# A change to a kernel

A Trainium2 kernel in raw Bass. Each change is traced through the code before it is run; then its result is given, and at the end why.

## The inputs

From the reference program:

~~~python
D_MODEL = 1024
BATCH = 1
SEQ = 512
DEPTH = 2
MEM_LEN = 256
N_MIXERS = 3
HEAD_DIM = 64
N_MIX_HEADS = 12
MIX_WIDTH = N_MIX_HEADS * HEAD_DIM
N_MEM_HEADS = 4
MEM_WIDTH = N_MEM_HEADS * HEAD_DIM
OUT_WIDTH = MIX_WIDTH + MEM_WIDTH
Q_BLOCK = 128
MLA_Q_RANK = 256
MLA_KV_RANK = 128
MLA_NOPE_DIM = 64
MLA_ROPE_DIM = 32
MLA_QK_DIM = MLA_NOPE_DIM + MLA_ROPE_DIM
MLA_V_DIM = 64
ROPE_THETA = 10000.0
MOBA_BLOCK = 256
MOBA_TOPK = 3
D_FF = 2816
CONV_WIDTH = 3
EPS = 1e-6
POS_OFFSET_MAX = 1024
FOX_IN = 3 * MIX_WIDTH + N_MIX_HEADS + MEM_WIDTH
MLA_IN = MLA_Q_RANK + MLA_KV_RANK + MLA_ROPE_DIM + MEM_WIDTH
MOBA_IN = 3 * MIX_WIDTH + MEM_WIDTH
DEPTH_2 = 1
ATTN_WIDTH = D_MODEL // 2
N_Q_HEADS = ATTN_WIDTH // HEAD_DIM
N_KV_HEADS = N_Q_HEADS // 4
Q_PER_KV = N_Q_HEADS // N_KV_HEADS
WINDOW = 128
BLOCK = 128
CONV_CH = D_MODEL // 4
CONV_WIDTH_2 = 31
MEM_WIDTH_2 = D_MODEL // 4
N_MEM_HEADS_2 = MEM_WIDTH_2 // HEAD_DIM
MIX_WIDTH_2 = ATTN_WIDTH + CONV_CH + MEM_WIDTH_2
def setup_inputs(seed=0):
    out = dict(first_inputs(seed))
    for name, value in second_inputs(seed + 1).items():
        if name != "x":
            out[name + "_2"] = value
    return out
def setup_inputs(seed=0):
    import zlib
    import numpy as np
    out = dict(_drawn_inputs(seed))
    spreads = {}
    factors = {'mem_norm': 8.0,
     'mem_q_gain': 8.0,
     'mem_k_gain': 8.0,
     'fox_q_gain': 4.802,
     'fox_k_gain': 4.248,
     'mla_qa_norm': 8.0,
     'mla_kva_norm': 5.012,
     'mla_q_gain': 8.0,
     'mla_k_gain': 8.0,
     'ffn_conv_b': 5.217,
     'g_ffn1_2': 3.58,
     'g_mix_2': 3.976,
     'g_q_2': 8.0,
     'g_k_2': 8.0,
     'sinks_2': 200.0,
     'b_dw_2': 33.816,
     'g_conv_ln_2': 30.685,
     'b_conv_ln_2': 64.0,
     'g_mem_2': 8.0,
     'g_mq_2': 8.0,
     'g_mk_2': 8.0,
     'g_ffn2_2': 3.858}
    for name, (base, spread) in spreads.items():
        noise = np.random.default_rng([zlib.crc32(name.encode()), seed]).standard_normal(out[name].shape)
        drawn = base * np.exp(spread * noise) if base else spread * noise
        out[name] = jnp.asarray(drawn.astype(out[name].dtype))
    for name, factor in factors.items():
        out[name] = (out[name] * factor).astype(out[name].dtype)
    return out
~~~

## The kernel

This version passes the check below. Parts that the changes do not touch are left out, as marked.

~~~python
from contextlib import ExitStack
import numpy as np
from concourse import mybir
F32 = mybir.dt.float32
F32R = mybir.dt.float32r
BF16 = mybir.dt.bfloat16
I32 = mybir.dt.int32
ALU = mybir.AluOpType
ACT = mybir.ActivationFunctionType
AX = mybir.AxisListType.X
T = 512
MEM = 256
D = 1024
KC = D // 128
FF = 2816
FC = FF // 128
HALF = FC // 2
EPS = 1e-6
NEG = -1.0e30
UT = 8
NRAW = 5
NSPL = 3
AHEAD = 2
TABLES = "natural_log_exp_and_others"
PI = float(np.pi)
C1 = 6.28125
C2 = float(np.float32(int((2 * np.pi - C1) * 2 ** 20) / 2 ** 20))
C3 = float(2 * np.pi - C1 - C2)
def weight_plan():
    t = []
    def out(name, layer, col, rows=8, row0=0):
        for k in range(rows):
            t.append((name, layer, row0 + 128 * k, col))
    def ffn(gate, up, down, layer, off):
        for s in range(2):
            for p in range(HALF):
                c = 128 * (HALF * s + p)
                out(gate, layer, c)
                out(up, layer, off + c)
            for c in range(8):
                out(down, layer, 128 * c, HALF, 128 * HALF * s)
    for name in ("w_mem_kv", "w_mem_kv_2"):
        for c in range(4):
            out(name, 0, 128 * c)
    for c in range(21):
        out("fox", 0, 128 * c)
    for c in range(8):
        out("w_out", 0, 128 * c)
    ffn("ffn_w_up", "ffn_w_up", "ffn_w_down", 0, FF)
    for c in range(6):
        out("mla", 0, 128 * c)
    for c in range(9):
        out("mla_q", 0, 128 * c, 2)
    for c in range(12):
        out("mla_kv", 0, 128 * c, 1)
    for c in range(8):
        out("w_out", 1, 128 * c)
    ffn("ffn_w_up", "ffn_w_up", "ffn_w_down", 1, FF)
    ffn("w_ffn1_gate_2", "w_ffn1_up_2", "w_ffn1_down_2", 0, 0)
    for c in range(12):
        out("w_in_2", 0, 128 * c)
    for c in range(8):
        out("w_out_2", 0, 128 * c)
    ffn("w_ffn2_gate_2", "w_ffn2_up_2", "w_ffn2_down_2", 0, 0)
    return t
PARAMS = [("mix0", 8), ("mix1", 8), ("nf0", 8), ("nf1", 8), ("memn", 8), ("f1", 8), ("mix2", 8), ("memn2", 8),
# ... lines 67 to 70 left out
def param_plan():
    at, n = {}, 0
    for name, k in PARAMS:
        at[name] = n
        n += k
    return at, n
class Queue:
    def __init__(self, sem):
        self.sem, self.ops, self.n, self.seen = sem, [], 0, {}
    def __call__(self, fn, *after, signal=True):
        self.wait(*after)
        self.ops.append((fn, self.sem if signal else None))
        if signal:
            self.n += 1
        return (self.sem, self.n) if signal else None
    def wait(self, *after):
        for a in after:
            if isinstance(a, list):
                self.wait(*a)
            elif a is not None and self.seen.get(a[0], 0) < a[1]:
                self.seen[a[0]] = a[1]
                self.ops.append((None, a))
    def play(self, eng):
        for fn, what in self.ops:
            if fn is None:
                eng.wait_ge(*what)
            else:
                ins = fn(eng)
                if what is not None:
                    ins.then_inc(what, 1)
class Ring:
    def __init__(self, items):
        self.items, self.free, self.at = items, [[] for _ in items], -1
    def take(self):
        self.at = (self.at + 1) % len(self.items)
        return self.at, self.items[self.at], self.free[self.at]
def program(nc, io):
    with ExitStack() as ctx:
        def sb(name, shape, dt=F32):
            return ctx.enter_context(nc.sbuf_tensor(name, shape, dt))
        def sem(name):
            return ctx.enter_context(nc.semaphore(name))
        PA, NPAR = param_plan()
        plan = weight_plan()
        n_units = (len(plan) + UT - 1) // UT
        pe, dve, act, pool, sp = (Queue(sem(n)) for n in ("s_pe", "s_dve", "s_act", "s_pool", "s_sp"))
        s_raw = [sem(f"s_raw{i}") for i in range(NRAW)]
        def dma(dst, src, s, count, *after):
            sp.wait(*after)
            sp.ops.append((lambda e: e.dma_start(dst, src).then_inc(s, 16), None))
            return (s, count)
        XT = sb("XT", [128, KC, T])
        HNh = sb("HNh", [128, KC, T], F32R)
        HNl = sb("HNl", [128, KC, T], F32R)
        RAW = [sb(f"RAW{i}", [128, 128 * UT]) for i in range(NRAW)]
        WH = [sb(f"WH{i}", [128, 128 * UT], F32R) for i in range(NSPL)]
        WL = [sb(f"WL{i}", [128, 128 * UT], F32R) for i in range(NSPL)]
        PAR = sb("PAR", [128, NPAR])
        CONST = sb("CONST", [128, 640])
        IDENT, ONES, BLK, PM, PB = (CONST[:, 128 * i:128 * i + 128] for i in range(5))
        CB = sb("CB", [128, 384], BF16)
        IDB, MCAUS, MPREV = (CB[:, 128 * i:128 * i + 128] for i in range(3))
        EPSC = sb("EPSC", [128, 2])
        ROPE = sb("ROPE", [128, 4, T])
        KMEM = sb("KMEM", [128, 3, 2, MEM])
        VMEM = sb("VMEM", [128, 2, 2, MEM])
        STAT = sb("STAT", [128, 2, 4, 16])
        NSINK = sb("NSINK", [128, 8])
        rs = Ring([sb(f"RS{i}", [128, T]) for i in range(2)])
        sq = Ring([sb(f"SQ{i}", [128, T]) for i in range(2)])
        tmp = Ring([sb(f"TMP{i}", [128, T]) for i in range(3)])
        base = nc.sbuf_base
        mixer = ExitStack()
        def mb(name, shape, dt=F32, stack=mixer):
            return stack.enter_context(nc.sbuf_tensor(name, shape, dt))
        QA = mb("QA", [128, 12, T])
        KA = mb("KA", [128, 12, T])
        VA = mb("VA", [128, 4, 768])
        MQ = mb("MQ", [128, 2, T])
        pp = Ring([mb(f"PP{i}", [128, T]) for i in range(3)])
        pt = Ring([mb(f"PT{i}", [128, T]) for i in range(2)])
        OT = mb("OT", [128, D])
        mixer.close()
        ffn_mem = ExitStack()
        Gh = mb("Gh", [128, HALF, T], F32R, ffn_mem)
        Gl = mb("Gl", [128, HALF, T], F32R, ffn_mem)
        cv = Ring([mb(f"CV{i}", [128, T], F32, ffn_mem) for i in range(4)])
        gf = Ring([mb(f"GF{i}", [128, T], F32, ffn_mem) for i in range(2)])
        ffn_mem.close()
        PS = [ctx.enter_context(nc.psum_tensor(f"PS{i}", [128, T], F32)) for i in range(8)]
        bank_free = [[] for _ in range(8)]
        def par(name, i=0, rows=slice(0, 128), n=1):
            a = PA[name] + i
            return PAR[rows, a:a + n]
        s_par, s_const, s_cb, s_pos, s_x, s_mem = (sem(n) for n in ("s_par", "s_const", "s_cb", "s_pos", "s_x", "s_mem"))
        s_cum, s_out = sem("s_cum"), sem("s_out")
        class Weights:
            def __init__(self):
                self.at = 0
                self.raw_free = {}
                self.used = {}
                self.loaded = -1
                self.ready = {}
            def load_to(self, u):
                while self.loaded < min(u, n_units - 1):
                    self.loaded += 1
                    v = self.loaded
                    dma(RAW[v % NRAW][:, :], io["w"][v], s_raw[v % NRAW], 16 * (v // NRAW + 1),
                        self.raw_free.get(v - NRAW))
            def prepare(self, u):
                if u >= n_units or u in self.ready:
                    return
                r, h, l = RAW[u % NRAW], WH[u % NSPL], WL[u % NSPL]
                landed = (s_raw[u % NRAW], 16 * (u // NRAW + 1))
                a = act(lambda e: e.activation(h[:, :], r[:, :], ACT.Copy), landed, self.used.get(u - NSPL))
                b = dve(lambda e: e.tensor_tensor(l[:, :], r[:, :], h[:, :], ALU.subtract), landed, a,
                        self.used.get(u - NSPL))
                self.raw_free[u] = [a, b]
                self.ready[u] = [a, b]
                self.load_to(u + NRAW)
            def tile(self, key):
                assert plan[self.at] == key, (plan[self.at], key)
                u, j = divmod(self.at, UT)
                if j == 0:
                    for v in range(u, u + AHEAD + 1):
                        self.prepare(v)
                self.at += 1
                last = j == UT - 1 or self.at == len(plan)
                c = slice(128 * j, 128 * j + 128)
                return WH[u % NSPL][:, c], WL[u % NSPL][:, c], self.ready[u], (u if last else None)
        W = Weights()
        tasks = []
        def tick():
            for t in list(tasks):
                try:
                    next(t)
                except StopIteration:
                    tasks.remove(t)
        def start(t):
            tasks.append(t)
        def flush():
            while tasks:
                tick()
        dense_at = [0]
        def dense(name, layer, col, rhs, N=T, row0=0, banks=(0, 1, 2, 3, 4)):
            b = banks[dense_at[0] % len(banks)]
            dense_at[0] += 1
            pe.wait(bank_free[b])
            n = len(rhs)
            for k, (xh, xl, got) in enumerate(rhs):
                wh, wl, ready, last = W.tile((name, layer, row0 + 128 * k, col))
                out = PS[b][:, 0:N]
                pe(lambda e, o=out, a=wh, x=xh, k=k: e.matmul(o, a, x, start=(k == 0), stop=False),
                   ready, got, signal=False)
                pe(lambda e, o=out, a=wh, x=xl: e.matmul(o, a, x, start=False, stop=False), signal=False)
                t = pe(lambda e, o=out, a=wl, x=xh, k=k: e.matmul(o, a, x, start=False, stop=(k == n - 1)),
                       signal=(last is not None or k == n - 1))
                if last is not None:
                    W.used[last] = t
            return b, t
        def split(src, h, l, *after):
            a = act(lambda e: e.activation(h, src, ACT.Copy), *after)
            b = dve(lambda e: e.tensor_tensor(l, src, h, ALU.subtract), a, *after)
            return [a, b]
        def rsqrt(bank, rows, N, scale, done):
            j, R, free = rs.take()
            a = act(lambda e: e.activation(R[rows, 0:N], PS[bank][rows, 0:N], ACT.Ln, bias=EPSC[rows, 0:1],
                                           scale=scale), done, free, t_eps)
            bank_free[bank] = [a]
            a = act(lambda e: e.activation(R[rows, 0:N], R[rows, 0:N], ACT.Exp, scale=-0.5), a)
            return j, R, a
        aux = [0]
        def aux_bank():
            aux[0] += 1
            return 5 + aux[0] % 2
        class ColumnNorm:
            def __init__(self, X, gain, N=T, at=0):
                self.X, self.gain, self.N, self.at0, self.n = X, gain, N, at, 0
                self.fed = []
            def feed(self, c, token):
                N = self.N
                j, S, free = sq.take()
                a = act(lambda e: e.activation(S[:, 0:N], self.X[:, c, 0:N], ACT.Square), token, free)
                self.fed.append(token)
                first, last = self.n == 0, self.n == KC - 1
                self.n += 1
                def later():
                    yield
                    self.token = pe(lambda e: e.matmul(PS[7][:, 0:N], ONES, S[:, 0:N], start=first, stop=last),
                                    a, t_const, bank_free[7] if first else [])
                    sq.free[j] = [self.token]
                t = later()
                next(t)
                start(t)
            def finish(self, hn_free):
                N, o = self.N, self.at0
                flush()
                j, R, a = rsqrt(7, slice(0, 128), N, 1.0 / D, self.token)
                out = []
                for c in range(KC):
                    i, B, free = tmp.take()
                    g = dve(lambda e, B=B, c=c: e.scalar_tensor_tensor(
                        B[:, 0:N], self.X[:, c, 0:N], par(self.gain, c), R[:, 0:N], ALU.mult, ALU.mult),
                        a, self.fed, free, t_par)
                    h, l = HNh[:, c, o:o + N], HNl[:, c, o:o + N]
                    t = split(B[:, 0:N], h, l, g, hn_free)
                    tmp.free[i] = t
                    out.append((h, l, t))
                rs.free[j] = [g]
                return out
        def head_norm(bank, done, N, scale, outs, res):
            j, S, free = sq.take()
            a = act(lambda e: e.activation(S[:, 0:N], PS[bank][:, 0:N], ACT.Square), done, free)
            yield
            b = aux_bank()
            p = pe(lambda e: e.matmul(PS[b][:, 0:N], BLK, S[:, 0:N], start=True, stop=True),
                   a, t_const, bank_free[b])
            sq.free[j] = [p]
            i, R, a = rsqrt(b, slice(0, 128), N, scale, p)
            got = []
            for rows, gain, dst in outs:
                got.append(dve(lambda e, r=rows, g=gain, d=dst: e.scalar_tensor_tensor(
                    d, PS[bank][r, 0:N], par(g, 0, r), R[r, 0:N], ALU.mult, ALU.mult), a, done, t_gain))
            rs.free[i] = got[-1:]
            bank_free[bank] = [a] + got[-1:]
            res.extend(got[-1:])
        def to_rows(bank, done, N, put, res):
            i, B, free = tmp.take()
            a = act(lambda e: e.activation(B[:, 0:N], PS[bank][:, 0:N], ACT.Copy), done, free)
            bank_free[bank] = [a]
            yield
            b = aux_bank()
            for k in range(N // 128):
                p = pe(lambda e, k=k: e.transpose(PS[b][:, 128 * k:128 * k + 128], B[:, 128 * k:128 * k + 128], IDENT),
                       a, t_const, bank_free[b] if k == 0 else [], signal=(k == N // 128 - 1))
            tmp.free[i] = [p]
            t = dve(lambda e: put(e, PS[b][:, 0:N].rearrange("p (k f) -> p k f", f=128)), p)
            bank_free[b] = [t]
            res.append(t)
        def rope(src, got, which, rot, adds, res):
            b = aux_bank()
            p = pe(lambda e: e.matmul(PS[b][:, :], rot, src, start=True, stop=True), got, t_const, bank_free[b])
            i, A, fa = tmp.take()
            k, B, fb = tmp.take()
            x = dve(lambda e: e.tensor_tensor(A[:, :], src, ROPE[:, 2 * which, :], ALU.mult), got, fa, t_rope)
            y = dve(lambda e: e.tensor_tensor(B[:, :], PS[b][:, :], ROPE[:, 2 * which + 1, :], ALU.mult), p, fb, t_rope)
            bank_free[b] = [y]
            for rows, dst in adds:
                z = dve(lambda e, r=rows, d=dst: e.tensor_tensor(d, A[r, :], B[r, :], ALU.add), x, y)
                res.append(z)
            tmp.free[i] = tmp.free[k] = [z]
            return p
        class Item:
            def __init__(self, q, k, masks, nk, vals, slot, got, sink=None):
                self.q, self.k, self.masks, self.nk, self.vals = q, k, masks, nk, vals
                self.slot, self.got, self.sink = slot, got, sink
        sring, tring = [0], [0]
        hn_used = [None]
        def attention(tiles, got_hn):
# ... lines 330 to 332 left out
            def score(i, n, it):
                b = sring[0] % 3
                sring[0] += 1
                pe.wait(bank_free[b], it.got, t_cb)
                p = pe(lambda e: e.matmul(PS[b][:, 0:it.nk], it.q, it.k, start=True, stop=not it.masks),
                       signal=not it.masks)
                for m, (c, mask) in enumerate(it.masks):
                    last = m == len(it.masks) - 1
                    p = pe(lambda e, c=c, mask=mask, last=last: e.matmul(PS[b][:, c:c + 128], IDB, mask,
                                                                         start=False, stop=last), signal=last)
                St = STAT[:, i % 2]
                s = it.slot
                m = dve(lambda e: e.tensor_reduce(St[:, 0, s:s + 1], PS[b][:, 0:it.nk], AX, ALU.max, negate=True),
                        p, stat.get(i - 2, []))
                if it.sink is not None:
                    m = dve(lambda e: e.tensor_tensor(St[:, 0, s:s + 1], St[:, 0, s:s + 1],
                                                      NSINK[:, it.sink:it.sink + 1], ALU.min), m, t_gain)
                j, P, free = pp.take()
                a = act(lambda e: e.activation(P[:, 0:it.nk], PS[b][:, 0:it.nk], ACT.Exp, bias=St[:, 0, s:s + 1],
                                               accum_out=St[:, 1, s:s + 1]), m, p, free, stat.get(i - 2, []))
                bank_free[b] = [a]
                return j, P, a
            def turn(i, n, it, j, P, a):
                b = 3 + tring[0] % 2
                tring[0] += 1
                pe.wait(bank_free[b], a)
                for k in range(it.nk // 128):
                    p = pe(lambda e, k=k: e.transpose(PS[b][:, 128 * k:128 * k + 128], P[:, 128 * k:128 * k + 128],
# ... lines 361 to 369 left out
            def values(i, n, it, m, Q, t):
                b, c = 6 + it.slot // 8, 64 * (it.slot % 8)
                first = it.slot in (0, 8)
                pe.wait(t, it.got, bank_free[b] if n == 0 or it.slot in (0, 8, 12) else [])
                nb = it.nk // 128
                for k in range(nb):
                    p = pe(lambda e, k=k: e.matmul(PS[b][:, c:c + 64], Q[:, 128 * k:128 * k + 128], it.vals[k],
                                                   start=(k == 0), stop=(k == nb - 1)), signal=(k == nb - 1))
                pt.free[m] = [p]
                return p
            def finish(i, p, a):
                St = STAT[:, i % 2]
                items = tiles[i]
                sinks = items[0].sink is not None
                used = sorted(it.slot for it in items)
                runs = [(lo, min(hi, lo + 8)) for lo in (0, 8) for hi in [lo + sum(1 for s in used if lo <= s < lo + 8)] if hi > lo]
                if sinks:
                    x = dve(lambda e: e.tensor_tensor(St[:, 2, 0:8], par("sink", 0, n=8), St[:, 0, 0:8], ALU.add), t_par, a)
                    x = act(lambda e: e.activation(St[:, 2, 0:8], St[:, 2, 0:8], ACT.Exp), x)
                    a = [a, dve(lambda e: e.tensor_tensor(St[:, 1, 0:8], St[:, 1, 0:8], St[:, 2, 0:8], ALU.add), x, a)]
                outs = []
                for lo, hi in runs:
                    r = dve(lambda e, lo=lo, hi=hi: e.reciprocal(St[:, 3, lo:hi], St[:, 1, lo:hi]), a)
                    b, w = 6 + lo // 8, hi - lo
                    free = state.get("ot", [])
                    t = dve(lambda e, b=b, w=w, lo=lo, hi=hi: e.tensor_tensor(
                        OT[:, 64 * lo:64 * hi].rearrange("p (h d) -> p h d", d=64),
                        PS[b][:, 0:64 * w].rearrange("p (h d) -> p h d", d=64),
                        St[:, 3, lo:hi].unsqueeze(2).broadcast_to([128, w, 64]), ALU.mult), r, p, free)
                    bank_free[b] = [t]
                    outs.append((lo, hi, t))
                stat[i] = [t]
                return outs
# ... lines 403 to 422 left out
            A, B = {}, {}
# ... lines 424 to 437 left out
        def chunk_of(c):
            return chunk_map[0](c)
        def project(name, layer, got, norm=None, hn=None):
            rhs = [(HNh[:, c, :], HNl[:, c, :], got) for c in range(KC)]
            for c in range(KC):
                b, p = dense(name, layer, 128 * c, rhs)
                t = dve(lambda e, b=b, c=c: e.tensor_tensor(XT[:, c, :], PS[b][:, :], XT[:, c, :], ALU.add), p)
                bank_free[b] = [t]
                norm.feed(c, t)
                tick()
            return p
        def ffn(gate, up, down, layer, off, rhs, conv, weight, norm):
            g_free = [None]
            for s in range(2):
                parts = [None] * HALF
                def conv_part(b, p, idx, lay, box):
                    k, B, free = cv.take()
                    w = lambda tap: par(f"cw{lay}", 3 * idx + tap)
                    a = act(lambda e: e.activation(B[:, :], PS[b][:, :], ACT.Identity, bias=par(f"cb{lay}", idx),
                                                   scale=w(2)), p, free, t_par)
                    a = dve(lambda e: e.scalar_tensor_tensor(B[:, 1:T], PS[b][:, 0:T - 1], w(1), B[:, 1:T],
                                                             ALU.mult, ALU.add), a, p)
                    a = dve(lambda e: e.scalar_tensor_tensor(B[:, 2:T], PS[b][:, 0:T - 2], w(0), B[:, 2:T],
                                                             ALU.mult, ALU.add), a)
                    bank_free[b] = [a]
                    box.append((k, B, a))
                for q in range(HALF):
                    c = HALF * s + q
                    if conv:
# ... lines 467 to 472 left out
                        a = act(lambda e, A=A: e.activation(A[:, :], A[:, :], ACT.Silu), ta)
                        i, G, free = gf.take()
                        t = dve(lambda e, G=G, A=A, B=B: e.tensor_tensor(G[:, :], A[:, :], B[:, :], ALU.mult), a, tb, free)
                        cv.free[k0] = cv.free[k1] = [t]
                    else:
                        b, p = dense(gate, layer, 128 * c, rhs)
                        k0, A, free = cv.take()
                        a = act(lambda e, A=A, b=b: e.activation(A[:, :], PS[b][:, :], ACT.Silu), p, free)
                        bank_free[b] = [a]
                        tick()
                        b, p = dense(up, layer, 128 * c, rhs)
                        i, G, free = gf.take()
                        t = dve(lambda e, G=G, A=A, b=b: e.tensor_tensor(G[:, :], A[:, :], PS[b][:, :], ALU.mult),
                                a, p, free)
                        cv.free[k0] = [t]
                        bank_free[b] = [t]
                        tick()
                    h, l = Gh[:, q, :], Gl[:, q, :]
                    w = split(G[:, :], h, l, t, g_free[0])
                    gf.free[i] = w
                    parts[q] = (h, l, w)
                for c in range(KC):
                    b, p = dense(down, layer, 128 * c, parts, row0=128 * HALF * s)
                    t = dve(lambda e, b=b, c=c: e.scalar_tensor_tensor(XT[:, c, :], PS[b][:, :], weight, XT[:, c, :],
                                                                       ALU.mult, ALU.add), p)
                    bank_free[b] = [t]
                    if s == 1:
                        if norm is not None:
                            norm.feed(c, t)
                        else:
                            dma(io["out"][:, c, :], XT[:, c, :], s_out, 16 * (c + 1), t)
                    tick()
                g_free[0] = p
            return p
        t_par = dma(PAR[:, :], io["par"], s_par, 16)
        t_const = dma(CONST[:, :], io["const"], s_const, 16)
        MT = [QA, KA]
        t_mem = []
        for m in range(2):
            t_mem.append(dma(MT[m][:, 0:8, 0:MEM], io["mem"][m], s_mem, 16 * (m + 1), t_mem))
        W.load_to(1)
        t_x = dma(XT[:, :, :], io["x"], s_x, 16)
        W.load_to(NRAW - 1)
        POS = [VA[:, 0, 0:T].bitcast(I32), OT[:, 0:T].bitcast(I32)]
        t_pos = []
        for m in range(2):
            t_pos.append(dma(POS[m], io["pos"][m], s_pos, 16 * (m + 1), t_pos))
        t_cb = dma(CB[:, :], io["cb"], s_cb, 16)
        t_eps = pool(lambda e: e.memset(EPSC[:, 0:1], EPS))
        t_one = pool(lambda e: e.memset(EPSC[:, 1:2], 1.0))
        pool(lambda e: e.tensor_scalar(NSINK[:, :], par("sink", 0, n=8), -1.0, None, ALU.mult), t_par)
        t_gain = pool(lambda e: e.tensor_scalar(par("mq0", 0, n=5), par("mq0", 0, n=5), 0.125, None, ALU.mult), t_par)
        t_gain = pool(lambda e: e.tensor_scalar(par("mlaq"), par("mlaq"), 96.0 ** -0.5, None, ALU.mult), t_gain)
        act(lambda e: e.preload_act_table_set(TABLES), signal=False)
        norms, hn = [], []
        for m in range(2):
            nm = ColumnNorm(MT[m], ("memn", "memn2")[m], MEM, MEM * m)
            for c in range(KC):
                nm.feed(c, t_mem[m])
                tick()
            hn.append(nm.finish([]))
        kv_got = [[], []]
        for m in range(2):
            for c in range(4):
                b, p = dense(("w_mem_kv", "w_mem_kv_2")[m], 0, 128 * c, hn[m], MEM)
                if c < 2:
                    dst = [(0, "mk0"), (1, "mk1")] if m == 0 else [(2, "gmk2")]
                    g = head_norm(b, p, MEM, 1 / 64, [(slice(0, 128), gn, KMEM[:, x, c, :]) for x, gn in dst], kv_got[m])
                else:
                    g = to_rows(b, p, MEM, lambda e, s, m=m, c=c: e.tensor_copy(
                        VMEM[:, m, :, 128 * (c - 2):128 * (c - 1)], s), kv_got[m])
                next(g)
                start(g)
                tick()
# ... lines 547 to 551 left out
        def mem_items(i, m, km):
            return [Item(MQ[64 * (h % 2):64 * (h % 2) + 64, h // 2, 128 * i:128 * i + 128],
                         KMEM[64 * (h % 2):64 * (h % 2) + 64, km, h // 2, :], [], MEM,
                         [VMEM[:, m, k, 64 * h:64 * h + 64] for k in range(2)], 12 + h, [mix_got, kv_got[m]])
                    for h in range(4)]
        lo, hi = slice(0, 64), slice(64, 128)
        def go(g):
            try:
                next(g)
                start(g)
            except StopIteration:
                pass
        mix_got = []
        CUM = OT[0:12, 0:T]
        NCUM = OT[0:12, T:2 * T]
        tq = pool(lambda e: e.memset(QA[64:66, :, :], 1.0), p)
        tk = pool(lambda e: e.memset(KA[64:66, :, :], 1.0), p)
        def decay(b, p):
            f, A, fa = tmp.take()
            k, B, fb = tmp.take()
            j, C, fc = sq.take()
            r = slice(0, 12)
            z = dve(lambda e: e.tensor_scalar(A[r, :], PS[b][r, :], par("bf", 0, r), None, ALU.add), p, fa, t_par)
            bank_free[b] = [z]
            x = act(lambda e: e.activation(B[r, :], A[r, :], ACT.Abs), z, fb)
            y = act(lambda e: e.activation(B[r, :], B[r, :], ACT.Exp, scale=-1.0), x)
            y = act(lambda e: e.activation(B[r, :], B[r, :], ACT.Ln, bias=EPSC[r, 1:2]), y, t_one)
            o = dve(lambda e: e.memset(C[r, :], 1.0), fc)
            z = dve(lambda e: e.tensor_scalar(A[r, :], A[r, :], 0.0, None, ALU.min), z, x)
# ... lines 581 to 588 left out
        def tables():
            i, PF, free = tmp.take()
            A, N, NF = (VA[:, k, 0:T] for k in (1, 2, 3))
            NI = N.bitcast(I32)
            last = []
            for w in range(2):
                z = dve(lambda e, w=w: e.tensor_copy(PF[:, :], POS[w]), t_pos, free, last)
                a = dve(lambda e, w=w: e.tensor_scalar(A, PF[:, :], par(f"fr{w}"), None, ALU.mult), z, t_par, last)
                for k, quarter in ((0, 0.25), (1, 0.0)):
                    x = dve(lambda e, q=quarter: e.tensor_scalar(NI, A, 1 / (2 * PI), q, ALU.mult, ALU.add), a, last)
                    x = dve(lambda e: e.tensor_copy(NF, NI), x)
                    R = ROPE[:, 2 * w + k, :]
# ... lines 601 to 609 left out
            for k in range(4):
                R = ROPE[:, k, :]
# ... lines 612 to 632 left out
        def full_tiles(rows, m, km):
            return [[Item(QA[rows, h, 128 * i:128 * i + 128], KA[rows, h, 0:128 * (i + 1)], [(128 * i, MCAUS)],
                          128 * (i + 1), [VA[:, k, 64 * h:64 * h + 64] for k in range(i + 1)], h, mix_got)
                     for h in range(12)] + mem_items(i, m, km) for i in range(4)]
# ... lines 637 to 648 left out
        for c in range(6):
            b, p = dense("mla", 0, 128 * c, hn)
            banks.append((b, p))
            if c == 2:
                i, KR, free = tmp.take()
                a = act(lambda e, b=b: e.activation(KR[:, :], PS[b][:, :], ACT.Copy), p, free)
                bank_free[b] = [a]
            if c < 2:
                go(head_norm(b, p, T, 1 / 64, [(slice(0, 128), "mq1", MQ[:, c, :])], mix_got))
            tick()
        flush()
        p_in = p
        kr = []
        KRR = OT[:, 0:T]
        p_rot = rope(KR[:, :], a, 0, PM, [(slice(0, 128), KRR)], kr)
        tmp.free[i] = [p_rot, kr[-1]]
        tk = pool(lambda e: e.tensor_copy(KA[64:96, :, :], KRR[64:96].unsqueeze(1).broadcast_to([32, 12, T])), kr)
        def latent_norm(chunks, gain, scale):
            bb = aux_bank()
            for n, c in enumerate(chunks):
                b, pc = banks[3 + c]
                j, S, free = sq.take()
                a = act(lambda e, b=b, S=S: e.activation(S[:, :], PS[b][:, :], ACT.Square), pc, free)
                p = pe(lambda e, n=n, S=S: e.matmul(PS[bb][:, :], ONES, S[:, :], start=(n == 0),
                                                    stop=(n == len(chunks) - 1)), a, bank_free[bb] if n == 0 else [])
                sq.free[j] = [p]
            i, R, a = rsqrt(bb, slice(0, 128), T, scale, p)
            for n, c in enumerate(chunks):
                b, pc = banks[3 + c]
                k, B, free = tmp.take()
                g = dve(lambda e, b=b, B=B, n=n: e.scalar_tensor_tensor(B[:, :], PS[b][:, :], par(gain, n), R[:, :],
                                                                        ALU.mult, ALU.mult), a, pc, free)
                bank_free[b] = [g]
                t = split(B[:, :], HNh[:, c, :], HNl[:, c, :], g, p_in)
                tmp.free[k] = t
                lat.append((HNh[:, c, :], HNl[:, c, :], t))
            rs.free[i] = [g]
        latent_norm((0, 1), "qa", 1 / 256)
        latent_norm((2,), "kva", 1 / 128)
        q_raw = [[] for _ in range(12)]
        k_raw = [[tk] for _ in range(12)]
        def copies(b, p, A, c, raw):
            x = act(lambda e: e.activation(A[0:64, 2 * c, :], PS[b][0:64, :], ACT.Copy), p)
            y = dve(lambda e: e.tensor_copy(A[0:64, 2 * c + 1, :], PS[b][64:128, :]), p)
            raw[2 * c].append(x)
            raw[2 * c + 1].append(y)
            bank_free[b] = [x, y]
        def rope_chunk(b, p, r):
            i, B, free = tmp.take()
            a = act(lambda e: e.activation(B[:, :], PS[b][:, :], ACT.Copy), p, free)
            bank_free[b] = [a]
            yield
            res = []
            x = rope(B[:, :], a, 0, PM, [(slice(32 * j, 32 * j + 32), QA[64:96, 4 * r + j, :]) for j in range(4)], res)
            tmp.free[i] = [x, res[-1]]
            for j in range(4):
                q_raw[4 * r + j].append(res[j])
        def norm96(A, h, raw, gain):
            r = slice(0, 96)
            j, S, free = sq.take()
            a = act(lambda e: e.activation(S[r, :], A[r, h, :], ACT.Square), raw, free)
            yield
            b = aux_bank()
            p = pe(lambda e: e.matmul(PS[b][r, :], ONES[r, 0:96], S[r, :], start=True, stop=True), a, bank_free[b])
            sq.free[j] = [p]
            i, R, a = rsqrt(b, r, T, 1 / 96, p)
            t = dve(lambda e: e.scalar_tensor_tensor(A[r, h, :], A[r, h, :], par(gain, 0, r), R[r, :], ALU.mult,
                                                     ALU.mult), a, raw, t_gain)
            rs.free[i] = [t]
            mix_got.append(t)
        for c in range(9):
            b, p = dense("mla_q", 0, 128 * c, lat[0:2])
            if c < 6:
                copies(b, p, QA, c, q_raw)
            else:
                go(rope_chunk(b, p, c - 6))
            tick()
        flush()
        for c in range(12):
            b, p = dense("mla_kv", 0, 128 * c, lat[2:3])
            if c < 6:
                copies(b, p, KA, c, k_raw)
                go(norm96(KA, 2 * c, k_raw[2 * c], "mlak"))
                go(norm96(KA, 2 * c + 1, k_raw[2 * c + 1], "mlak"))
            else:
                ch = c - 6
                go(to_rows(b, p, T, lambda e, s, ch=ch: e.tensor_copy(VA[:, :, 128 * ch:128 * ch + 128], s), mix_got))
                go(norm96(QA, 2 * ch, q_raw[2 * ch], "mlaq"))
                go(norm96(QA, 2 * ch + 1, q_raw[2 * ch + 1], "mlaq"))
            tick()
        flush()
        got = attention(full_tiles(slice(0, 96), 0, 1), [p])
        norm = ColumnNorm(XT, "nf1")
        p = project("w_out", 1, got, norm)
        hn = norm.finish([p])
        norm = ColumnNorm(XT, "f1")
        p = ffn("ffn_w_up", "ffn_w_up", "ffn_w_down", 1, FF, hn, True, 1.0, norm)
        act(lambda e: e.preload_act_table_set(TABLES), signal=False)
        hn = norm.finish([p])
        norm = ColumnNorm(XT, "mix2")
        p = ffn("w_ffn1_gate_2", "w_ffn1_up_2", "w_ffn1_down_2", 0, 0, hn, False, 0.5, norm)
        act(lambda e: e.preload_act_table_set(TABLES), signal=False)
        hn = norm.finish([p])
        mix_got = []
        HP = KA[:, 0:4, :].rearrange("p h t -> p (h t)")
        HW = T + 30
        HX = [HP[:, 0:HW], HP[:, HW:2 * HW]]
        CA = [KA[:, 4, :], KA[:, 5, :]]
        SG = [KA[:, 6, :], KA[:, 7, :]]
        zero = [pool(lambda e, c=c: e.memset(HX[c][:, 0:30], 0.0), p) for c in range(2)]
        q_rot = [[] for _ in range(5)]
        def rotated(n):
            res = []
            yield
            yield
            rope(QA[:, n, :], q_rot[n], 1, PB, [(slice(0, 128), QA[:, n, :])], res)
            mix_got.extend(res)
        glu = {}
        conv_ops = []
        for c in range(12):
            b, p = dense("w_in_2", 0, 128 * c, hn)
            if c < 2:
# ... lines 771 to 773 left out
                if c == 1:
                    act(lambda e: e.preload_act_table_set(TABLES), signal=False)
            elif c < 4:
                n = c - 2
# ... lines 778 to 792 left out
        def conformer():
            t = [None, None]
            for n in range(2):
                t[n] = dve(lambda e, n=n: e.tensor_scalar(CA[n], HX[n][:, 30:30 + T], par("dw", 31 * n + 30),
                                                          par("db", n), ALU.mult, ALU.add), glu[n])
                for k in range(30):
                    t[n] = dve(lambda e, n=n, k=k: e.scalar_tensor_tensor(CA[n], HX[n][:, k:k + T], par("dw", 31 * n + k),
                                                                          CA[n], ALU.mult, ALU.add), t[n])
                    if k % 3 == 2:
                        yield
            b = 5
            for n in range(2):
                p = pe(lambda e, n=n: e.matmul(PS[b][:, :], ONES, CA[n], start=(n == 0), stop=(n == 1)), t,
                       bank_free[b] if n == 0 else [])
            for n in range(2):
                t[n] = dve(lambda e, n=n: e.scalar_tensor_tensor(CA[n], PS[b][:, :], -1 / 256, CA[n], ALU.mult,
                                                                 ALU.add), p, t[n])
            bank_free[b] = [t[1]]
            a = []
            for n in range(2):
                a.append(act(lambda e, n=n: e.activation(SG[n], CA[n], ACT.Square), t[n]))
            for n in range(2):
                p = pe(lambda e, n=n: e.matmul(PS[b][:, :], ONES, SG[n], start=(n == 0), stop=(n == 1)), a,
                       bank_free[b] if n == 0 else [])
            j, R, x = rsqrt(b, slice(0, 128), T, 1 / 256, p)
            for n in range(2):
                t[n] = dve(lambda e, n=n: e.scalar_tensor_tensor(CA[n], CA[n], par("lg", n), R[:, :], ALU.mult,
                                                                 ALU.mult), x, t[n])
            rs.free[j] = [t[1]]
            conv_done.extend(t)
        conv_done = []
        cf = conformer()
        next(cf)
        start(cf)
        blk = []
        for i in range(4):
            k0 = max(0, i - 1)
            nk = 128 * (i + 1 - k0)
            masks = [(0, MPREV), (128, MCAUS)] if i else [(0, MCAUS)]
            items = []
            for h in range(8):
                r = lo if h < 4 else hi
                items.append(Item(QA[r, h % 4, 128 * i:128 * i + 128], QA[r, 4, 128 * k0:128 * k0 + nk], masks, nk,
                                  [VA[:, k0 + k, 64 * (h // 4):64 * (h // 4) + 64] for k in range(nk // 128)],
                                  h, mix_got, sink=h))
            mem = mem_items(i, 1, 2)
            for it in mem:
                it.slot -= 4
            blk.append(items + mem)
        chunk_map[0] = lambda c: c if c < 4 else c + 2
        got = attention(blk, [p_in])
        for n in range(2):
            a = act(lambda e, n=n: e.activation(SG[n], CA[n], ACT.Silu, bias=par("lb", n)), conv_done)
            got.extend(split(SG[n], HNh[:, 4 + n, :], HNl[:, 4 + n, :], a, p_in))
        act(lambda e: e.preload_act_table_set(TABLES), signal=False)
        norm = ColumnNorm(XT, "f2")
        p = project("w_out_2", 0, got, norm)
        hn = norm.finish([p])
        ffn("w_ffn2_gate_2", "w_ffn2_up_2", "w_ffn2_down_2", 0, 0, hn, False, 0.5, None)
        sp.wait((s_out, 16 * KC))
        assert W.at == len(plan)
        block = ctx.enter_context(nc.Block())
        block.tensor(pe.play)
        block.vector(dve.play)
        block.scalar(act.play)
        block.gpsimd(pool.play)
        block.sync(sp.play)
def lay_out(x):
    f = {k: np.asarray(v) for k, v in x.items()}
    fox = f["fox_w_in"][0]
    pad = np.zeros((D, 116), fox.dtype)
    mla = f["mla_w_in"][0]
    kr = mla[:, 384:416]
    qu = f["mla_w_q_up"][0].reshape(256, 12, 96)
    kvu = f["mla_w_kv_up"][0].reshape(128, 12, 128)
    w2 = f["w_in_2"][0]
    q2 = w2[:, 0:512].reshape(D, 2, 4, 64).transpose(0, 2, 1, 3).reshape(D, 512)
    src = {
        "w_mem_kv": f["w_mem_kv"], "w_mem_kv_2": f["w_mem_kv_2"][0],
        "fox": np.concatenate([fox[:, 2304:2316], pad, fox[:, :2304], fox[:, 2316:]], 1),
        "mla": np.concatenate([mla[:, 416:], kr, kr, kr, kr, mla[:, :384]], 1),
        "mla_q": np.concatenate([qu[:, :, :64].reshape(256, 768), qu[:, :, 64:].reshape(256, 384)], 1),
        "mla_kv": np.concatenate([kvu[:, :, :64].reshape(128, 768), kvu[:, :, 64:].reshape(128, 768)], 1),
        "w_in_2": np.concatenate([w2[:, 1024:1280], w2[:, 768:1024], q2, w2[:, 512:768], w2[:, 1280:]], 1),
    }
    def tile(key):
        name, layer, r, c = key
        a = src[name] if name in src else f[name][layer]
        return a[r:r + 128, c:c + 128]
    plan = weight_plan()
# ... lines 883 to 886 left out
    def cols(a):
        return a.reshape(-1, 128).T
    def twice(a):
        return np.concatenate([a, a]).reshape(128, 1)
    def rows(a):
        return np.concatenate([a, np.zeros(128 - a.size, a.dtype)]).reshape(128, 1)
# ... lines 893 to 895 left out
    p = {
# ... lines 897 to 907 left out
        "fr0": np.tile(fr0, 8).reshape(128, 1), "fr1": np.concatenate([half, half]).reshape(128, 1),
# ... lines 909 to 913 left out
    def chunks(a):
        return a.T.reshape(8, 128, -1).transpose(1, 0, 2)
    eye = np.eye(128, dtype=np.float32)
    blk = np.kron(np.eye(2), np.ones((64, 64)))
    def rot(width, half):
        m = np.zeros((128, 128))
        for g in range(0, 128, width):
            for j in range(half):
                m[g + j + half, g + j] = -1.0
                m[g + j, g + j + half] = 1.0
        return m
# ... lines 925 to 932 left out
def kernel(**inputs):
    import concourse.bacc as bacc
    from concourse.bass_utils import run_bass_kernel_spmd as run
    nc = bacc.Bacc("TRN2", target_bir_lowering=False, num_devices=1)
    laid = {k: np.ascontiguousarray(v) for k, v in lay_out(inputs).items()}
    io = {k: nc.dram_tensor(f"in_{k}", v.shape, mybir.dt.from_np(v.dtype), kind="ExternalInput").ap()
          for k, v in laid.items()}
    io["out"] = nc.dram_tensor("out_x", (128, KC, T), F32, kind="ExternalOutput").ap()
    program(nc, io)
    r = run(nc, [{f"in_{k}": v for k, v in laid.items()}], core_ids=[0])
    got = r.results[0]["out_x"]
    return np.ascontiguousarray(got.transpose(1, 0, 2).reshape(D, T).T)[None]
~~~

## The check

Each version is built for the chip and then run in the instruction-level simulator with its race detector on. The run must end, and the outputs must be finite and agree with the reference within bounds. A version can fail by a data race, a semaphore race, a deadlock, NaN or inf, wrong values, a read of memory that it has not written, or a refusal by the build. The simulator fills memory that was never written with NaN and refuses most reads of bytes that still belong to an earlier tile. The race detector takes semaphore waits and drains, with what follows from them, as order. Queue order serves between TensorE's matmuls and transposes, except in the row-tile case below; on another engine it does not order a compute instruction's write after an earlier compute instruction's read, whatever the distance. It also counts as data races, when nothing orders them, two engines on one PSUM bank and 32-partition quadrant, reads included; two matmuls from different row tiles of one tiling mode into one bank and quadrant; and two Pool instructions in which different Q7 cores both read or both write the same 16 partitions, the cores being counted from each operand's start partition. A wait on an engine's compute instruction covers its earlier compute instructions. Most reads of SBUF or PSUM bytes last written under another tensor's name are refused, padding included.

## Change 1, to the kernel above

~~~diff
--- before.py
+++ after.py
@@ -18,9 +18,9 @@
 EPS = 1e-6
 NEG = -1.0e30
 UT = 8
-NRAW = 5
-NSPL = 3
-AHEAD = 2
+NRAW = 4
+NSPL = 2
+AHEAD = 1
 TABLES = "natural_log_exp_and_others"
 PI = float(np.pi)
 C1 = 6.28125
@@ -130,6 +130,11 @@
         IDENT, ONES, BLK, PM, PB = (CONST[:, 128 * i:128 * i + 128] for i in range(5))
         CB = sb("CB", [128, 384], BF16)
         IDB, MCAUS, MPREV = (CB[:, 128 * i:128 * i + 128] for i in range(3))
+        CR = sb("CR", [128, 256], F32R)
+        ONESR, BLKR = CR[:, 0:128], CR[:, 128:256]
+        sq_parts = Ring([(sb(f"SQH{i}", [128, T], F32R), sb(f"SQL{i}", [128, T], F32R)) for i in range(2)])
+        ACC = sb("ACC", [128, T])
+        acc_free = [[]]
         EPSC = sb("EPSC", [128, 2])
         ROPE = sb("ROPE", [128, 4, T])
         KMEM = sb("KMEM", [128, 3, 2, MEM])
@@ -254,17 +259,17 @@
                 self.fed.append(token)
                 first, last = self.n == 0, self.n == KC - 1
                 self.n += 1
-                def later():
-                    yield
-                    self.token = pe(lambda e: e.matmul(PS[7][:, 0:N], ONES, S[:, 0:N], start=first, stop=last),
-                                    a, t_const, bank_free[7] if first else [])
-                    sq.free[j] = [self.token]
-                t = later()
-                next(t)
-                start(t)
+                if first:
+                    self.sum = dve(lambda e: e.tensor_copy(ACC[:, 0:N], S[:, 0:N]), a, acc_free[0])
+                else:
+                    self.sum = dve(lambda e: e.tensor_tensor(ACC[:, 0:N], ACC[:, 0:N], S[:, 0:N], ALU.add), a, self.sum)
+                sq.free[j] = [self.sum]
+                if last:
+                    self.token = pe(lambda e: e.matmul(PS[7][:, 0:N], ONES, ACC[:, 0:N], start=True, stop=True),
+                                    self.sum, t_const, bank_free[7])
+                    acc_free[0] = [self.token]
             def finish(self, hn_free):
                 N, o = self.N, self.at0
-                flush()
                 j, R, a = rsqrt(7, slice(0, 128), N, 1.0 / D, self.token)
                 out = []
                 for c in range(KC):
@@ -278,19 +283,37 @@
                     out.append((h, l, t))
                 rs.free[j] = [g]
                 return out
+        def square_sums(S, r, N, ones, a):
+            w, (SQH, SQL), free = sq_parts.take()
+            t = split(S[r, 0:N], SQH[r, 0:N], SQL[r, 0:N], a, free)
+            def sums(j, scale):
+                b = aux_bank()
+                pe(lambda e: e.matmul(PS[b][:, 0:N], ones[r, :], SQH[r, 0:N], start=True, stop=False), t, t_cr,
+                   bank_free[b], signal=False)
+                p = pe(lambda e: e.matmul(PS[b][:, 0:N], ones[r, :], SQL[r, 0:N], start=False, stop=True))
+                sq_parts.free[w] = [p]
+                i, R, free = rs.take()
+                x = dve(lambda e: e.tensor_scalar(S[r, 0:N], PS[b][r, 0:N], scale, EPS, ALU.mult, ALU.add), p, t, a)
+                bank_free[b] = [x]
+                y = act(lambda e: e.activation(R[r, 0:N], S[r, 0:N], ACT.Ln), x, free)
+                y = act(lambda e: e.activation(R[r, 0:N], R[r, 0:N], ACT.Exp, scale=-0.5), y)
+                z = pool(lambda e: e.tensor_tensor(S[r, 0:N], S[r, 0:N], R[r, 0:N], ALU.mult), y)
+                z = dve(lambda e: e.scalar_tensor_tensor(S[r, 0:N], S[r, 0:N], -0.5, R[r, 0:N], ALU.mult, ALU.mult), z)
+                z = dve(lambda e: e.scalar_tensor_tensor(R[r, 0:N], S[r, 0:N], 1.5, R[r, 0:N], ALU.add, ALU.mult), z)
+                sq.free[j] = [z]
+                return i, R, z, x
+            return sums
         def head_norm(bank, done, N, scale, outs, res):
+            r = slice(0, 128)
             j, S, free = sq.take()
             a = act(lambda e: e.activation(S[:, 0:N], PS[bank][:, 0:N], ACT.Square), done, free)
+            sums = square_sums(S, r, N, BLKR, a)
             yield
-            b = aux_bank()
-            p = pe(lambda e: e.matmul(PS[b][:, 0:N], BLK, S[:, 0:N], start=True, stop=True),
-                   a, t_const, bank_free[b])
-            sq.free[j] = [p]
-            i, R, a = rsqrt(b, slice(0, 128), N, scale, p)
+            i, R, y, a = sums(j, scale)
             got = []
             for rows, gain, dst in outs:
                 got.append(dve(lambda e, r=rows, g=gain, d=dst: e.scalar_tensor_tensor(
-                    d, PS[bank][r, 0:N], par(g, 0, r), R[r, 0:N], ALU.mult, ALU.mult), a, done, t_gain))
+                    d, PS[bank][r, 0:N], par(g, 0, r), R[r, 0:N], ALU.mult, ALU.mult), y, a, done, t_gain))
             rs.free[i] = got[-1:]
             bank_free[bank] = [a] + got[-1:]
             res.extend(got[-1:])
@@ -518,6 +541,7 @@
         for m in range(2):
             t_pos.append(dma(POS[m], io["pos"][m], s_pos, 16 * (m + 1), t_pos))
         t_cb = dma(CB[:, :], io["cb"], s_cb, 16)
+        t_cr = act(lambda e: e.activation(CR[:, :], CONST[:, 128:384], ACT.Copy), t_const)
         t_eps = pool(lambda e: e.memset(EPSC[:, 0:1], EPS))
         t_one = pool(lambda e: e.memset(EPSC[:, 1:2], 1.0))
         pool(lambda e: e.tensor_scalar(NSINK[:, :], par("sink", 0, n=8), -1.0, None, ALU.mult), t_par)
@@ -706,14 +730,12 @@
         def norm96(A, h, raw, gain):
             r = slice(0, 96)
             j, S, free = sq.take()
-            a = act(lambda e: e.activation(S[r, :], A[r, h, :], ACT.Square), raw, free)
+            a = pool(lambda e: e.tensor_tensor(S[r, :], A[r, h, :], A[r, h, :], ALU.mult), raw, free)
+            sums = square_sums(S, r, T, ONESR, a)
             yield
-            b = aux_bank()
-            p = pe(lambda e: e.matmul(PS[b][r, :], ONES[r, 0:96], S[r, :], start=True, stop=True), a, bank_free[b])
-            sq.free[j] = [p]
-            i, R, a = rsqrt(b, r, T, 1 / 96, p)
+            i, R, y, a = sums(j, 1 / 96)
             t = dve(lambda e: e.scalar_tensor_tensor(A[r, h, :], A[r, h, :], par(gain, 0, r), R[r, :], ALU.mult,
-                                                     ALU.mult), a, raw, t_gain)
+                                                     ALU.mult), y, raw, t_gain)
             rs.free[i] = [t]
             mix_got.append(t)
         for c in range(9):
~~~

### Trace

1. Hunks in order.
- `NRAW` 4, `NSPL` 2, `AHEAD` 1: fewer `RAW`, `WH`, `WL` slots, new `s_raw` counts.
- New SBUF: `CR` (F32R, `ONESR`, `BLKR`), ring `sq_parts` of two `(SQH, SQL)` pairs, `ACC`, `acc_free`.
- `ColumnNorm.feed`: squares are summed into `ACC` on VectorE, then one matmul goes into `PS[7]`. The task `later` and the `flush()` in `finish` go.
- `square_sums`: splits `S` into `SQH`/`SQL`, two matmuls into aux bank 5 or 6, Ln, Exp, one Pool and two VectorE operations on `S` and `R`.
- `head_norm` uses it with `BLKR`.
- `t_cr` fills `CR` from `CONST[:, 128:384]`.
- `norm96`: the square moves to Pool, and it uses `square_sums` with `ONESR`, rows 0:96.

2. Space. Removed: one `RAW`, one `WH`, one `WL`, 3 × 4096 = 12288 bytes per partition. Added: `CR` 1024, four parts 8192, `ACC` 2048 = 11264. The total shrinks by 1024 bytes.

3. Weight ring. At unit u, j = 0, `prepare(u+1)` writes `WH[(u+1) % 2]` after `self.used.get(u-1)`. Is that token set? The last tile of unit u−1 went through `dense` earlier, and `W.used[last] = t` stored it. Unit 0 prepares 0 and 1 (slots 0, 1); unit 1 prepares 2 (slot 0, waits `used[0]`). `load_to(u + NRAW)` loads unit v into `RAW[v % 4]` after `raw_free[v-4]`, set two lines above. Unit 4: `s_raw[0]` count 32, and `landed` is also 32. The ring holds.

4. `ACC`. First feed writes `ACC[:, 0:N]` after `acc_free[0]`, the previous norm's matmul. Each add waits `self.sum`, and `sq.free[j] = [self.sum]` is set at once, before the slot is taken again. The matmul waits `self.sum`, `t_const`, `bank_free[7]`. `self.token` is set in the eighth feed, so `finish` finds it without `flush()`. In `ffn` the tasks were only `later`; `project` follows `attention`, partly left out. No fault here.

5. `CR`. `CONST` columns 128:256 are `ONES` and 256:384 are `BLK`, matching `ONESR`, `BLKR`. The first matmul waits `t_cr`. With `r = 0:96` the operands are `ONESR[0:96, :]` and `SQH[0:96]`, both from partition 0, output 128 partitions × 512 fp32, one bank; rows 0:96 of `SQH` were written by `split`. Pool's operands in `norm96` and `square_sums` are all SBUF and start at partition 0.

6. Waits inside `sums`. `x` overwrites `S` after `p, t, a`, so after both readers in `split`. Pool's `z` waits the Exp, which waited the Ln, the last reader of `S`. `sq.free[j]`, `sq_parts.free[w]` and `rs.free[i]` are all stored in the second phase. Are slots taken again before that? In the `w_mem_kv` loop `start(g)` is followed by `tick()`, which runs phase two in the same trip. In the `mla_kv` loop two `go(norm96(...))` take slots 0 and 1 of `sq` and `sq_parts`, and `tick()` completes both. Two takes, two slots.

7. Pool neighbours. Trip c: square for head 2c, square for 2c+1, then two `z` multiplies. Every operand starts at partition 0, so the same core serves the same 16 partitions. The exception is `tk`, which writes `KA[64:96, :, :]` starting at partition 64; the K squares wait on it through `k_raw = [[tk] ...]`, and later Pool instructions follow those waits. For Q heads, `raw` holds the ScalarE or VectorE copy and `res[j]`.

8. PSUM bank sharing on the dense bank in `head_norm`. ScalarE's Square reads `PS[bank]`; VectorE's final read waits `y`, which follows the Square through `split`, `p`, `x`. `bank_free[bank]` holds VectorE tokens `x` and `got[-1]`, and both follow the Square. On the aux bank only TensorE and VectorE's `x` meet: `x` waits `p`, and the next user waits `bank_free[b] = [x]`. In trips c ≥ 6 `to_rows` and two `norm96` alternate banks, for example 6, 5, 6; the third waits the copy of the first. `rope` and `latent_norm` wait `bank_free` as well.

9. Deadlock? In one tick VectorE holds x1, z1, z1', t1, x2 in order; ScalarE Ln2 waits x2 and `rs.free`; Pool z2 waits Exp2. Every token waited on was enqueued earlier in program order, so no cycle forms.

10. Arithmetic. Let v = scale·sum + EPS and r = v^(−1/2). `x` gives S = v; Ln and Exp give R = r. Pool: S = v·r. Next `scalar_tensor_tensor(S, S, -0.5, R, mult, mult)`: S = −0.5·v·r². Last: R = (S + 1.5)·r. That is the Newton step r·(1.5 − 0.5·v·r²), with v·r² ≈ 1, so R ≈ r. Argument order matches `scalar_tensor_tensor(CA, PS, -1/256, CA, mult, add)` in `conformer`, (in0 op scalar) op in1. v ≥ 1e-6, so Ln is finite. The split sum is ones·SQH + ones·SQL, `start=True` on the first only, and ones and zeros are exact.

11. Other callers. The FoX projection loop (after `tables`, left out) and lines 778 to 792 are not printed, and they call `head_norm` or take `sq`. In the old code `sq.free[j]` was also stored only after the yield, so the slot lifetime in program order is unchanged; `sq_parts` has the same depth and is taken only by a subset of `sq` users, with take and release in the same phases. `decay` takes `sq` directly; its release is left out.

12. Removed `flush()` at `hn = norm.finish([p])` after `w_mem_kv`: lines 547 to 551 are left out. The last `to_rows` task there already ended in the `tick()` of trip c = 3, so `kv_got` is complete. The eighth `feed` now issues the `PS[7]` matmul at once; bank 7 is otherwise used by `values`, whose `finish` stores `bank_free[b] = [t]` before `project` runs.

13. Names. `SQH`, `SQL`, `ACC`, `CR` are allocated before `mixer` and alias nothing. `CR` is written as F32R by ScalarE, `SQH` by ScalarE and `SQL` by VectorE, so every F32R matmul operand has an F32R writer. For `N = MEM` only columns 0:256 are written and read.

14. Weighing. No certain fault appears in the printed lines. The riskiest new access is the overwrite of `S` by `x` and then Pool while ScalarE and VectorE read it, closed by the waits `p, t, a` on `x` and `y` on Pool's `z`; next is the two-slot `WH` reuse, closed by `self.used.get(u - NSPL)`. The unprinted callers leave some doubt. The forecast is a pass.

Verdict before the run: it passes the check (chance of passing: 77 in 100).

### Result

The version failed with a data race.

~~~text
RaceCondition: Serialization hazard (Pool instruction with Q7 core 0 writing SBUF partitions 64-79 then Pool instruction with Q7 core 4 writing SBUF partitions 64-79): the earlier instruction is Pool instruction #16 and engine Pool is only synchronized with Pool instructions through #14 when the current instruction issues; two Q7 cores both reading, or both writing, the same 16 SBUF partitions at the same time can corrupt data and hang the Pool engine (seen on trn2 hardware). Make the Pool engine wait for the earlier instruction's completion before it issues the current one.
Earlier instruction:
I-18401 :  PL Memset out=[dt.float32@KA_set+393216:[[6144, 2], [1, 6144]]] mode=Const constant=1065353216  update:S[s_pool]++1
Current instruction:
I-18403 :  PL TensorTensor wait:S[s_act]>=97 out=[dt.float32@SQ1_set:[[512, 128], [1, 512]]] in=[dt.float32@SQ1_set:[[512, 128], [1, 512]], dt.float32@RS1_set:[[512, 128], [1, 512]]] op=AluOpType.mult  update:S[s_pool]++1
~~~

## Trying a fix

Pool instruction #16 is the memset `tk` on `KA[64:66, :, :]`. Its operand starts at partition 64, so Q7 core 0 writes in partitions 64-79. The current instruction is the multiply `z` of `square_sums`, from a `head_norm`: `SQ1` and `RS1` start at partition 0, so core 4 writes 64-79. Its wait, `s_act` >= 97 from the Exp, leaves Pool synchronized with itself only through #14. The change set this off by putting `z` on Pool; step 7 weighed only the later `tk` copy. One repair is to make Pool wait for #16 before the multiplies that follow it. `pool.wait(tk)` directly after the memset does so, covers the memset `tq` as well, and leaves `square_sums` usable before `tk` exists. The later copy into `KA[64:96]` is already waited on through `k_raw`.

~~~diff
--- before.py
+++ after.py
@@ -591,4 +591,5 @@
         tq = pool(lambda e: e.memset(QA[64:66, :, :], 1.0), p)
         tk = pool(lambda e: e.memset(KA[64:66, :, :], 1.0), p)
+        pool.wait(tk)
         def decay(b, p):
             f, A, fa = tmp.take()
~~~

Pool now waits for its own count at `tk`, so both memsets have completed before the first FoX multiply issues. The memset depends only on `p`, an earlier TensorE token, so the wait closes no cycle. No count or space changes. Before the MLA copy, `kr` follows VectorE operations that waited for the Pool multiplies. The left-out callers and Pool instructions may still hide a second fault, which keeps some doubt; a pass is likely. Chance of passing: 82 in 100.

The patched version passed the check.

The run confirms that one wait after the `tk` memset clears the reported race and that it hid no second fault the check finds; the patched version was not run on a chip. It cures the fault and keeps the whole change, giving up only the overlap of the two memsets with the next Pool instruction. Calling the multiply a FoX one guessed at left-out lines. No other printed place needs mending.

## Why change 1 failed

The check counts two unordered Pool instructions as a race when different Q7 cores both read or both write the same 16 partitions, with cores counted from each operand's start partition. The rule comes from the check and the message.

In the passing kernel `head_norm` issued nothing on Pool. `tq` and `tk` both start at 64, and the next printed Pool instruction comes a layer later.

The message reports corruption and hangs on trn2. `KA` and `SQ1` share no bytes.

The trace in hindsight. Step 7 applied the right rule to one place only: "Every operand starts at partition 0 ... The exception is `tk`, which writes `KA[64:96, :, :]`". It followed Pool's neighbours in the `mla_kv` loop and assumed that copy was the only Pool operand off partition 0. No step visited the printed memsets of `QA[64:66, :, :]` and `KA[64:66, :, :]`.

Step 11 said that the FoX loop and lines 778 to 792 call `head_norm` or take `sq`, but checked only ring slots. The loop itself is left out. The printed code still showed the risk: `head_norm` now issues a 128-partition Pool write, `z` waits only `y`, and nothing in `head_norm` or `square_sums` names `tq` or `tk`. The patched version puts the missing wait beside the memset, so the helper stays as the change wrote it.

Step 14's "No certain fault appears" and its ranking of risks followed from that gap. The byte sums of step 2 and the semaphore counts of step 3 recount correctly. The trace named no fault at all.

To carry over. When a change adds a Pool instruction to a shared helper, list every Pool instruction in the kernel with the start partition of each operand. For each caller, check that a wait on Pool's semaphore, a chain of waits that follows from it, or an explicit drain of Pool separates the new instruction from any other Pool instruction in which a different Q7 core writes the 16 partitions that the new one writes, or reads those that it reads, even in another tensor.
